# A change to a kernel

A Trainium2 kernel in Tile. Each change is traced through the code before it is run; then its result is given, and at the end why.

## The inputs

From the reference program:

~~~python
D_MODEL = 1024
BATCH = 1
SEQ = 512
DEPTH = 1
GLA_HEADS = 4
GLA_DK = 64
GLA_DV = 128
GLA_LOWRANK = 16
GLA_TAU = 16.0
GLA_CHUNK = 64
MOBA_HEADS = 8
MOBA_DH = 64
MOBA_BLOCK = 256
MOBA_TOPK = 3
MOBA_QCHUNK = 128
REL_BUCKETS = 32
REL_MAX_DIST = 128
MEM_LEN = 256
MEM_HEADS = 4
MEM_DH = 128
N_GROUPS = 4
EXPERTS_PER_GROUP = 8
N_EXPERTS = N_GROUPS * EXPERTS_PER_GROUP
TOPK_IN_GROUP = 2
D_EXPERT = 512
MOE_BLOCK = 128
EPS = 1e-6
GLA_QK = GLA_HEADS * GLA_DK
GLA_V = GLA_HEADS * GLA_DV
MOBA_W = MOBA_HEADS * MOBA_DH
MEM_W = MEM_HEADS * MEM_DH
IN_SPLITS = (GLA_QK, GLA_QK, GLA_V, GLA_V, GLA_LOWRANK, MOBA_W, MOBA_W, MOBA_W, D_MODEL, D_MODEL)
D_IN = sum(IN_SPLITS)
SPLIT_POINTS = tuple(sum(IN_SPLITS[:i + 1]) for i in range(len(IN_SPLITS) - 1))
kernel_name = 'hybrid_gla_moba_hmoe_block'
_drawn_inputs = setup_inputs
def setup_inputs(seed: int = 0) -> dict:
    key = jax.random.key(seed)
    ks = jax.random.split(key, 26)
    f32 = jnp.float32
    L = DEPTH
    def nrm(k, shape, scale):
        return jax.random.normal(k, shape, f32) * scale
    def gain(k, shape):
        return 1.0 + 0.02 * jax.random.normal(k, shape, f32)
    return {
        'x': nrm(ks[0], (BATCH, SEQ, D_MODEL), 1.0),
        'mem': nrm(ks[1], (BATCH, MEM_LEN, D_MODEL), 1.0),
        'g_mem': gain(ks[2], (D_MODEL,)),
        'rel_bias': nrm(ks[3], (REL_BUCKETS, MOBA_HEADS), 0.5),
        'g_mix': gain(ks[4], (L, D_MODEL)),
        'w_in': nrm(ks[5], (L, D_MODEL, D_IN), D_MODEL ** -0.5),
        'w_alpha_up': nrm(ks[6], (L, GLA_LOWRANK, GLA_QK), GLA_LOWRANK ** -0.5),
        'b_alpha': nrm(ks[7], (L, GLA_QK), 0.1),
        'g_gla_head': gain(ks[8], (L, GLA_HEADS, GLA_DV)),
        'w_proj_gla': nrm(ks[9], (L, GLA_V, D_MODEL), GLA_V ** -0.5),
        'w_proj_moba': nrm(ks[10], (L, MOBA_W, D_MODEL), MOBA_W ** -0.5),
        'w_out': nrm(ks[11], (L, D_MODEL, D_MODEL), D_MODEL ** -0.5),
        'g_cross': gain(ks[12], (L, D_MODEL)),
        'w_cq': nrm(ks[13], (L, D_MODEL, MEM_W), D_MODEL ** -0.5),
        'w_ckv': nrm(ks[14], (L, D_MODEL, 2 * MEM_W), D_MODEL ** -0.5),
        'w_co': nrm(ks[15], (L, MEM_W, D_MODEL), MEM_W ** -0.5),
        'g_moe': gain(ks[16], (L, D_MODEL)),
        'w_router_group': nrm(ks[17], (L, D_MODEL, N_GROUPS), D_MODEL ** -0.5),
        'b_router_group': nrm(ks[18], (L, N_GROUPS), 0.01),
        'w_router_expert': nrm(ks[19], (L, D_MODEL, N_EXPERTS), D_MODEL ** -0.5),
        'b_router_expert': nrm(ks[20], (L, N_EXPERTS), 0.01),
        'w_exp_gate': nrm(ks[21], (L, N_EXPERTS, D_MODEL, D_EXPERT), D_MODEL ** -0.5),
        'w_exp_up': nrm(ks[22], (L, N_EXPERTS, D_MODEL, D_EXPERT), D_MODEL ** -0.5),
        'w_exp_down': nrm(ks[23], (L, N_EXPERTS, D_EXPERT, D_MODEL), D_EXPERT ** -0.5),
        'g_final': gain(ks[24], (D_MODEL,)),
    }
def setup_inputs(seed=0):
    import zlib
    import numpy as np
    out = dict(_drawn_inputs(seed))
    spreads = {}
    factors = {'g_mem': 6.391,
     'g_gla_head': 3.826,
     'g_cross': 8.0,
     'b_router_group': 22.688,
     'b_router_expert': 26.8,
     'g_final': 8.145,
     'g_moe': 8.0}
    for name, (base, spread) in spreads.items():
        noise = np.random.default_rng([zlib.crc32(name.encode()), seed]).standard_normal(out[name].shape)
        drawn = base * np.exp(spread * noise) if base else spread * noise
        out[name] = __import__('jax').numpy.asarray(drawn.astype(out[name].dtype))
    for name, factor in factors.items():
        out[name] = (out[name] * factor).astype(out[name].dtype)
    return out
~~~

## The kernel

This version passes the check below. Parts that the changes do not touch are left out, as marked.

~~~python
import math
from contextlib import ExitStack
from itertools import islice
import numpy as np
import concourse.bass as bass
import concourse.tile as tile
from concourse import mybir
from concourse._compat import with_exitstack
F32 = mybir.dt.float32
F32R = mybir.dt.float32r
BF16 = mybir.dt.bfloat16
I16 = mybir.dt.int16
I32 = mybir.dt.int32
U8 = mybir.dt.uint8
U32 = mybir.dt.uint32
AF = mybir.ActivationFunctionType
ALU = mybir.AluOpType
AX = mybir.AxisListType
P = 128
T = 512
NT = T // P
D = 1024
KD = D // P
NE = 32
CAP = 64
ESTR = 512
NX = (2 * T) // CAP
MASKED = -1.0e30
LOWEST = -3.0e38
EPS = 1e-6
def _t5_buckets():
    n = np.arange(256)
    nf = np.maximum(n, 1).astype(np.float32)
    large = 16 + (np.log(nf / np.float32(16)) / np.float32(math.log(8.0)) * np.float32(16)).astype(np.int32)
    large = np.minimum(large, 31)
    return np.where(n < 16, n, large)
def _shape_constants():
    p = np.arange(P)
    tri = ((p[:, None] <= p[None, :]) & (p[:, None] // 64 == p[None, :] // 64)).astype(np.float32)
    upper = (p[:, None] < p[None, :]).astype(np.float32)
    jcode = np.array([ESTR * e + s for e in range(4) for s in range(CAP)], np.int16).view(np.float32)
    e512 = np.arange(NE, dtype=np.float32) * ESTR
    row = np.concatenate([jcode, e512, np.arange(NE, dtype=np.float32), np.arange(NX, dtype=np.float32)])
    keep = np.concatenate(
        [np.eye(P, dtype=np.float32), np.tile(row, (P, 1)), (p % CAP).astype(np.float32)[:, None]], axis=1
    )
    onehot = np.zeros((P, 256), np.float32)
    bucket = _t5_buckets()
    for u in range(256):
        onehot[bucket[255 - u], u] += 1.0
        onehot[31, u] -= 1.0
    early = np.concatenate([tri, upper, onehot], axis=1)
    return np.ascontiguousarray(keep), np.ascontiguousarray(early)
C_KEEP, C_EARLY = _shape_constants()
def bcast_rows(ap, n):
    return bass.AP(tensor=ap.tensor, offset=ap.offset, ap=[[0, P], [1, n]])
@with_exitstack
def block_kernel(ctx, tc, x, mem, g_mem, rel_bias, g_mix, w_in, w_alpha_up, b_alpha, g_gla_head, w_proj_gla,
                 w_proj_moba, w_out, g_cross, w_cq, w_ckv, w_co, g_moe, w_router_group, b_router_group,
                 w_router_expert, b_router_expert, w_exp_gate, w_exp_up, w_exp_down, g_final, c_keep, c_early,
                 out):
    nc = tc.nc
    V, S, G, PE, SY = nc.vector, nc.scalar, nc.gpsimd, nc.tensor, nc.sync
# ... lines 64 to 67 left out
    cp = ctx.enter_context(tc.tile_pool(name="cp", bufs=1))
    bp = ctx.enter_context(tc.tile_pool(name="bp", bufs=NB))
    mp = ctx.enter_context(tc.tile_pool(name="mp", bufs=MB))
    sp = ctx.enter_context(tc.tile_pool(name="sp", bufs=4))
    pp = ctx.enter_context(tc.tile_pool(name="pp", bufs=8, space=bass.MemoryType.PSUM))
    dp = ctx.enter_context(tc.tile_pool(name="dp", bufs=1, space=bass.MemoryType.DRAM))
    ctx.enter_context(tc.manual_schedule(engines=MANUAL))
    def blk(name, shape, dt=F32):
        return bp.tile([P] + list(shape), dt, tag="b", name=name)
    packed = []
    def med(name, shape, dt=F32, parts=P):
        if packed and name in ("oha", "hid"):
            return packed[0](shape)
        return mp.tile([parts] + list(shape), dt, tag="m", name=name)
    def small(name, shape, dt=F32):
        few = math.prod(shape) <= 8
        return sp.tile([P] + list(shape), dt, tag="few" if few else f"s_{name}", name=name, bufs=NS if few else 1)
    def ps(name, shape, parts=P):
        return pp.tile([parts] + list(shape), F32, tag="p", name=name)
    def cut(b):
        at = [0]
        def take(shape, dt=F32):
            size = math.prod(shape) * mybir.dt.size(dt) // 4
            o, at[0] = at[0], at[0] + size
            ap = b[:, o:at[0]]
            if dt != F32:
                ap = ap.bitcast(dt)
            return ap.rearrange("p (a b) -> p a b", b=shape[-1]) if len(shape) > 1 else ap
        return take
    def rows2(name, n, w=T, dt=F32):
        per = 1024 // w
        b = [blk(f"{name}{i}", [per, w], dt) for i in range(-(-n // per))]
        return [b[k // per][:, k % per, :] for k in range(n)]
    def hilo(name, n=KD, w=T):
        return rows2(name + "h", n, w, F32R), rows2(name + "l", n, w, F32R)
    def f(ap):
        return ap.bitcast(F32)
    def mm3(o, lh, ll, rh, rl, first, last):
        PE.matmul(o, lh, rh, start=first, stop=False)
        PE.matmul(o, lh, rl, start=False, stop=False)
        PE.matmul(o, ll, rh, start=False, stop=last)
    def mm(o, l, r, first=True, last=True, **kw):
        PE.matmul(o, l, r, start=first, stop=last, **kw)
    def tcol(t):
        return slice(t * P, (t + 1) * P)
    marks = set()
    def weave(main, fill):
        for req in main:
            if isinstance(req, str):
                while req not in marks:
                    next(fill)
            else:
                while req > 0:
                    step = next(fill, None)
                    if step is None:
                        break
                    req -= step
    def drain(*gens):
        for g in gens:
            for _ in g:
                pass
    def steps(g, n):
        for _ in range(n):
            next(g, None)
    def chain(*gens):
        for g in gens:
            yield from g
    plan, loaded, ready, used = [], [], [], [0]
    def wview(w):
        return w.rearrange("(k p) n -> p k n", p=P)
    def add_feat(w, c0, nt):
        for i in range(nt):
            plan.append((wview(w)[:, :, c0 + i * P:c0 + (i + 1) * P], KD, P))
    def add_rows(w, c0, n, kparts=(4, 4)):
        kk = 0
        for kn in kparts:
            plan.append((wview(w)[:, kk:kk + kn, c0:c0 + n], kn, n))
            kk += kn
# ... lines 146 to 166 left out
    for c in range(2):
        for q in range(2):
            plan.append((wview(w_co)[:, 2 * q:2 * q + 2, 512 * c:512 * c + 512], 2, 512))
    def split(hi, lo, src, eng=V):
        S.activation(hi, src, AF.Copy)
        eng.tensor_tensor(lo, src, f(hi), op=ALU.subtract)
    def wload(n):
        while len(loaded) < min(n, len(plan)):
            src, k, w = plan[len(loaded)]
            raw = blk("wraw", [k, w])
            SY.dma_start(raw, src)
            loaded.append(raw)
    def wsplit(n, eng=V):
        wload(n)
        while len(ready) < min(n, len(plan)):
            _, k, w = plan[len(ready)]
            hi, lo = blk("whi", [k, w], F32R), blk("wlo", [k, w], F32R)
            split(hi, lo, loaded[len(ready)], eng)
            ready.append((hi, lo))
    def wnext(k, n):
        i = used[0]
        assert plan[i][1:] == (k, n), (i, plan[i][1:], k, n)
        used[0] += 1
        wload(i + 1 + AHEAD)
        wsplit(i + 1 + SAHEAD)
        return ready[i]
    keep = cp.tile([P, C_KEEP.shape[1]], F32, name="keep")
    x_in = [blk(f"xi{t}", [D]) for t in range(NT)]
    g_row = bp.tile([1, D], F32, tag="b", name="g_row")
# ... lines 196 to 205 left out
    ident = keep[:, 0:128]
# ... lines 207 to 211 left out
    first, route = cut(blk("first", [D])), cut(blk("route", [D]))
# ... lines 213 to 220 left out
    neghalf = cp.tile([P, 4], F32, name="neghalf")
    ones_c = cp.tile([P, 1], BF16, name="ones_c")
# ... lines 223 to 230 left out
    def keep_warm(n):
        o = ps("warm", [P])
        for _ in range(n):
            mm(o, ones_b, ones_b)
# ... lines 235 to 238 left out
        g_ps = ps("gb_ps", [512])
# ... lines 240 to 255 left out
    def norm_rows(rows, gain):
        return scaled_rows(rows, rms_scale(rows), gain)
    def scaled_rows(rows, r, gain):
        xr = blk("xr", [D])
        V.scalar_tensor_tensor(xr, rows, r, gain, op0=ALU.mult, op1=ALU.mult)
        return xr
    class Feat:
        def __init__(self, name, n=KD, w=T):
            self.per = 1024 // w
            self.hb = [blk(f"{name}h{i}", [self.per, w], F32R) for i in range(n // self.per)]
            self.lb = [blk(f"{name}l{i}", [self.per, w], F32R) for i in range(n // self.per)]
            self.hi = [self.hb[k // self.per][:, k % self.per, :] for k in range(n)]
            self.lo = [self.lb[k // self.per][:, k % self.per, :] for k in range(n)]
        def put(self, k0, cols, src):
            parts = [((k0 + j) // self.per, src[:, j:j + self.per, :]) for j in range(0, src.shape[1], self.per)]
            for b, part in parts:
                S.activation(self.hb[b][:, :, cols], part, AF.Copy)
            for b, part in parts:
                V.tensor_tensor(self.lb[b][:, :, cols], part, f(self.hb[b][:, :, cols]), op=ALU.subtract)
    def to_feat(xr, dst, t, between=lambda: None):
        for h in range(2):
            if h:
                between()
            t_ps = ps("tps", [4, P])
            for j in range(4):
                PE.transpose(t_ps[:, j, :], xr[:, (4 * h + j) * P:(4 * h + j + 1) * P], ident)
            dst.put(4 * h, tcol(t), t_ps)
    def feat(o, wh, wl, xh, xl, us=0.65):
        nk = len(xh)
        for k in range(nk):
            mm3(o, wh[:, k, :], wl[:, k, :], xh[k], xl[k], k == 0, k == nk - 1)
            yield us
    def in_feat(n, evac, src, mark=None, w=T):
        for i in range(n):
            wh, wl = wnext(KD, P)
            o = ps("fo", [w])
            yield from feat(o, wh, wl, src.hi, src.lo, 0.65 * w / T)
            evac(i, o)
        marks.add(mark)
    def in_rows(n, evac, src, nt=NT, mark=None):
        acc = [ps(f"ro{t}", [n]) for t in range(nt)]
# ... lines 297 to 313 left out
    V.tensor_tensor_reduce(out=junk[:, 1], in0=x_in[0][:, 512:], in1=x_in[0][:, 512:], scale=1.0 / D, scalar=EPS,
                           op0=ALU.mult, op1=ALU.add, accum_out=ssq[:, 1:2])
# ... lines 316 to 332 left out
    used[0] = 5
# ... lines 334 to 365 left out
    tbd = dp.tile([8, P, 384], F32, name="tbd")
    tbias = []
    def load_bias():
        SY.dma_start(tbd, tb.rearrange("h (a u) -> h a u", a=1).to_broadcast([8, P, 384]))
        tbias.extend(rows2("tbias", 8, 256))
        tap = tbd[:, :, :]
        for h in range(8):
            SY.dma_start(tbias[h], bass.AP(tensor=tap.tensor, offset=tap.offset + 127 + P * 384 * h,
                                           ap=[[383, P], [1, 256]]))
    kmT, qmT, vm = [], [], []
    halves = slice(0, 64), slice(64, 128)
    def keys(i, o):
        hl = rows2(f"km{i}", 4, dt=F32R)
        for a, own in enumerate(halves):
# ... lines 380 to 383 left out
        for a, own in enumerate(halves):
# ... lines 385 to 388 left out
        for a, own in enumerate(halves):
# ... lines 390 to 393 left out
    def queries(i, o):
        rows = rows2(f"qm{i}", 2, dt=F32R)
        for a, own in enumerate(halves):
            S.activation(rows[a][own], o[own], AF.Copy, scale=0.125)
        for a, own in enumerate(halves):
            V.scalar_tensor_tensor(rows[a][halves[1 - a]], o[own], 0.125, f(rows[a][own]), op0=ALU.mult,
                                   op1=ALU.subtract)
            qmT.append(rows[a])
    def project():
        yield from in_feat(2, lambda i, o: S.activation(qk[2 + i], o, AF.Copy), hT)
        yield from in_feat(2, lambda i, o: S.activation(qk[i], o, AF.Copy, scale=0.125), hT, mark="qk")
        for j in range(2):
            yield from in_rows(256, lambda t, o: S.activation(vg[t][:, 256 * j:256 * j + 256], o, AF.Copy), hT)
        marks.add("v")
        yield from in_feat(4, keys, hT)
        yield from in_feat(4, queries, hT)
        vm.extend(rows2("vm", NT))
        for j in range(2):
            yield from in_rows(256, lambda t, o: S.activation(vm[t][:, 256 * j:256 * j + 256], o, AF.Copy), hT)
    gla_out = []
    def gla():
# ... lines 415 to 443 left out
        def c3(ap):
            return ap.rearrange("p (c t) -> p c t", t=64)
# ... lines 446 to 497 left out
        for t in range(NT):
            G.tensor_tensor(rg[t], rg[t], ghb, op=ALU.mult)
        def finish(t, ot):
            t_ps = ps("ogt", [4, P])
            for h in range(4):
                PE.transpose(t_ps[:, h, :], ot[:, h, :], ident)
            og.put(0, tcol(t), t_ps)
# ... lines 505 to 544 left out
    def gates():
        for z in (zg, zm):
            z.extend(rows2("z", 8))
            yield from in_feat(8, lambda i, o: S.activation(z[i], o, AF.Copy), hT)
    def moba():
        def scores(hp, i):
            L = (i + 1) * P
# ... lines 552 to 575 left out
        def normalise(i, res):
            for pr, sm in res:
                if i > 1:
                    V.tensor_tensor(sm[:, 0:1], sm[:, 0:1], sm[:, 1:2], op=ALU.add)
                ri = small("ri", [1])
                V.reciprocal(ri, sm[:, 0:1])
                V.tensor_scalar(pr[:, 0:(i + 1) * P], pr[:, 0:(i + 1) * P], ri, None, op0=ALU.mult)
        def transposed(i, res):
            pts = []
            for pr, _ in res:
                t_ps = ps("ptp", [i + 1, P])
                for j in range(i + 1):
                    PE.transpose(t_ps[:, j, :], pr[:, tcol(j)], ident)
                pt = med("pt", [i + 1, P])
                S.activation(pt, t_ps, AF.Copy)
                pts.append(pt)
            return pts
        def values(hp, i, pts, o_ps):
            for j in range(i + 1):
                for half in range(2):
                    h = 2 * hp + half
                    sl = slice(64 * half, 64 * half + 64)
                    mm(o_ps[sl, tcol(i)], vm[j][:, h * 64:(h + 1) * 64], pts[half][:, j, :], j == 0, j == i,
                       skip_group_check=True)
        items = [(hp, i) for hp in range(4) for i in range(NT)]
        prev, o_ps = None, {}
        def finish(hp, i, pts):
            if i == 0:
                o_ps[hp] = ps("mo_ps", [T])
            values(hp, i, pts, o_ps[hp])
            if i == NT - 1:
                split(om.hi[hp], om.lo[hp], o_ps[hp])
# ... lines 608 to 654 left out
    def out_half(c):
        wos = [wnext(2, 512) for q in range(4)]
        def part(o, t, ks):
            for k in ks:
                mm3(o, mT.hi[k][:, tcol(t)], mT.lo[k][:, tcol(t)], wos[k // 2][0][:, k % 2, :],
                    wos[k // 2][1][:, k % 2, :], k == 0, k == KD - 1)
# ... lines 661 to 689 left out
    def queries(h, o):
        split(qc[0][h], qc[1][h], o)
        if h == 1:
            S.activation(small("warm", [1]), neghalf[:, 0:1], AF.Exp)
        wsplit(used[0] + QW[h])
# ... lines 695 to 707 left out
    gcol = cp.tile([P, KD], F32, name="gcol")
# ... lines 709 to 714 left out
    gfeat = cp.tile([P, KD], F32, name="gfeat")
    V.tensor_copy(gfeat.rearrange("p (q j) -> p j q", j=2), gps2)
    V.tensor_tensor(wr, wr, gcol.rearrange("p (k a) -> p k a", a=1).to_broadcast([P, KD, 40]), op=ALU.mult)
    SC = 1.0 / math.sqrt(128.0)
# ... lines 719 to 723 left out
    def c_scores(t):
        sc_c[t] = [ps("cs_ps", [2, 256]) for hh in range(2)]
        for h in range(4):
            mm3(sc_c[t][h // 2][:, h % 2, :], qc[0][h][:, tcol(t)], qc[1][h][:, tcol(t)], kc[0][:, h, :], kc[1][:, h, :],
                True, True)
# ... lines 729 to 740 left out
    def c_normalise(t):
        for pr, sm in pr_c[t]:
            ri = small("ri2", [2])
            V.reciprocal(ri, sm)
            for a in range(2):
                V.tensor_scalar(pr[:, a, :], pr[:, a, :], ri[:, a:a + 1], None, op0=ALU.mult)
    def c_transpose(t):
        pt_c[t] = ptc = blk("ptc", [4, 2, P])
        for hh, (pr, _) in enumerate(pr_c.pop(t)):
            t_ps = ps("ptc_ps", [4, P])
            for a in range(2):
                for j in range(2):
                    PE.transpose(t_ps[:, 2 * a + j, :], pr[:, a, tcol(j)], ident)
            S.activation(ptc[:, 2 * hh:2 * hh + 2].rearrange("p a j q -> p (a j) q"), t_ps, AF.Copy)
    def c_values(t):
        ptc = pt_c.pop(t)
        o_ps = ps("co_ps", [4, P])
        for h in range(4):
            for j in range(2):
                mm(o_ps[:, h, :], vc[:, j, tcol(h)], ptc[:, h, j, :], j == 0, j == 1)
        oc[t] = med("och", [4, P], F32R), med("ocl", [4, P], F32R)
        split(*oc[t], o_ps)
# ... lines 763 to 775 left out
    def c_residual(t, c):
        xs = x_sb[t][:, 512 * c:512 * c + 512]
        V.tensor_tensor(xs, x2o.pop((t, c)), xs, op=ALU.add)
        junk = med("sqj", [512])
        S.activation(junk, xs, AF.Square, scale=1.0 / math.sqrt(D), accum_out=ssq[t][:, c:c + 1])
    def c_feat(t, h):
        t_ps = ps("hx_ps", [4, P])
        for j in range(4):
            PE.transpose(t_ps[:, j, :], x_sb[t][:, (4 * h + j) * P:(4 * h + j + 1) * P], ident)
        S.activation(hx[t][:, 4 * h:4 * h + 4, :], t_ps, AF.Copy)
    def c_logits(t):
        l_ps = ps("l_ps", [40])
        for k in range(KD):
            mm(l_ps, hx[t][:, k, :], wr[:, k, :], k == 0, k == KD - 1)
        V.scalar_tensor_tensor(lg[:, t, :], l_ps, r2[t], rbias, op0=ALU.mult, op1=ALU.add)
    def c_scale(t):
        ms = small("ms", [1])
        V.scalar_tensor_tensor(ms, ssq[t][:, 0:1], EPS, ssq[t][:, 1:2], op0=ALU.add, op1=ALU.add)
        r2[t] = small("rr", [1])
        G.tensor_tensor(r2[t], ms, neghalf[:, 0:1], op=ALU.pow)
    def paired(x):
        return x.rearrange("a (q p j) -> a q j p", p=P, j=2)
    def c_high(t):
        S.activation(xrh[t].rearrange("a (q j p) -> a q j p", p=P, j=2), paired(x_sb[t]), AF.Copy, scale=r2[t])
    def c_low(t):
        for q in range(KD // 2):
            h = slice(2 * q * P, 2 * (q + 1) * P)
            lo, hi = (x[t][:, h].rearrange("a (j p) -> a j p", j=2) for x in (xrl, xrh))
            V.scalar_tensor_tensor(lo, x_sb[t][:, h].rearrange("a (p j) -> a j p", j=2), r2[t], f(hi), op0=ALU.mult,
                                   op1=ALU.subtract)
    def load_gate_up(e):
        for q in range(4):
            for w in (w_exp_gate, w_exp_up):
                b = blk("we", [2, 512])
                SY.dma_start(b, wexp(w, e, 2 * q, 2 * q + 2))
                yield b
    def load_down(e):
        for q in range(4):
            b = blk("we", [D])
            SY.dma_start(b.rearrange("p (k n) -> p k n", k=1), wexp(w_exp_down, e, q, q + 1))
            yield b
    experts = [chain(load_gate_up(e), load_down(e)) for e in range(NE)]
    blocks = [[] for _ in range(NE)]
    eloads = [0]
    def eload(n):
        while eloads[0] < min(n, 12 * NE):
            e = eloads[0] // 12
            blocks[e].append(next(experts[e]))
            eloads[0] += 1
    def wexp(w, e, k0, k1):
        rows = w[0][e] if isinstance(e, int) else w[0][e].rearrange("a k n -> (a k) n")
        return rows[k0 * P:k1 * P, :].rearrange("(p k) n -> p k n", p=P)
    def rt(name, shape, dt=F32):
        return cp.tile([P] + list(shape), dt, name="rt_" + name)
    def bc(ap, shape):
        return ap.to_broadcast([P] + shape)
    gl = lg[:, :, 0:4]
    top = [route([NT, 8]) for i in range(3)]
    gm, m1, m2 = (m[:, :, 0:1] for m in top)
    OH = [route([NT, NE]) for i in range(2)]
    OHb = rt("OHb", [NT, NE], BF16)
    code = rt("code", [NT, 2])
    def first_max(i, vals, t):
        V.max(top[i][:, t, :], vals)
        at = small("at", [8], U32)
        V.max_index(at, top[i][:, t, :], vals)
        pos = small("pos", [1])
        V.tensor_copy(pos, at[:, 0:1])
        return pos
# ... lines 845 to 856 left out
    def c_code(t):
        rk_ps = ps("rk_ps", [NE])
        mm(rk_ps, ones_b, e4, True, False)
        for s in range(t):
            mm(rk_ps, ones_b, OHb[:, s, :], False, False)
        mm(rk_ps, upper, OHb[:, t, :], False, True)
        for i in range(2):
            junk = small("rkj", [NE])
            V.tensor_tensor_reduce(out=junk, in0=rk_ps, in1=OH[i][:, t, :], scale=1.0, scalar=0.0, op0=ALU.mult,
                                   op1=ALU.add, accum_out=code[:, t, i:i + 1])
    def tile_hots(oh, rel, t, ns, a=None):
        a = med("oha", [ns]) if a is None else a
        V.tensor_scalar(a, jc[:, 0:ns], rel[:, t, 0:1], None, op0=ALU.is_equal)
        V.scalar_tensor_tensor(oh[:, t, :], jc[:, 0:ns], rel[:, t, 1:2], a, op0=ALU.is_equal, op1=ALU.add)
    def c_gather_part(t, kk, q):
        for a in range(2):
            mm(g0[kk][:, a, :], (xrh, xrl)[q][t][:, tcol(2 * kk + a)], oh[:, t, :], t == 0 and a == 0 and q == 0,
               t == NT - 1 and q == 1, skip_group_check=True)
    def c_gather(t, kks=range(KD // 2)):
        for kk in kks:
            if t == 0:
                g0[kk] = ps("g_ps", [2, 4 * CAP])
            for q in range(2):
                if not (t == NT - 1 and q == 0):
                    c_gather_part(t, kk, q)
            if t == NT - 1:
                k = 2 * kk
                S.activation(xT[k], g0[kk][:, 0, :], AF.Copy, scale=gfeat[:, k:k + 1])
                V.tensor_scalar(xT[k + 1], g0[kk][:, 1, :], gfeat[:, k + 1:k + 2], None, op0=ALU.mult)
    ge, gs, ex, den = (route([NT, n]) for n in (4, 1, 1, 1))
    wts = rt("wts", [NT, 2])
    sid = rt("sid", [NE])
    cw = []
    def c_weights():
        V.tensor_tensor(ge, gl, bc(gm, [NT, 4]), op=ALU.subtract)
        V.tensor_tensor(ex, m2, m1, op=ALU.subtract)
        S.activation(ge, ge, AF.Exp)
        S.activation(ex, ex, AF.Exp)
        V.tensor_reduce(gs, ge, axis=AX.X, op=ALU.add)
        V.scalar_tensor_tensor(den, ex, 1.0, gs, op0=ALU.add, op1=ALU.mult)
        V.reciprocal(wts[:, :, 0:1], den)
        V.tensor_tensor(wts[:, :, 1:2], wts[:, :, 0:1], ex, op=ALU.mult)
        V.tensor_scalar(sid, e512, pslot, None, op0=ALU.add)
    def c_bcast():
        cw.extend((med("codes", [2, T], I16), blk("wts", [2, T])))
        for q, src in enumerate((code, wts)):
            for i in range(2):
                b_ps = ps("cb_ps", [T])
                for t in range(NT):
                    PE.transpose(b_ps[:, tcol(t)], bc(src[:, t, i:i + 1], [P]), ident)
                S.activation(cw[q][:, i, :], b_ps, AF.Copy)
                yield
    g0, oh = {}, blk("oh", [NT, 4 * CAP], F32R)
    xT = rows2("xT", KD, 4 * CAP)
# ... lines 911 to 920 left out
    wco.extend(wnext(2, 512) for _ in range(2))
# ... lines 922 to 926 left out
    wco.extend(wnext(2, 512) for _ in range(2))
# ... lines 928 to 978 left out
    def spill_list():
        ct_ps = ps("ct_ps", [NE])
        for t in range(NT):
            mm(ct_ps, ones_b, OHb[:, t, :], t == 0, t == NT - 1)
        extra = rt("extra", [NE])
        V.tensor_scalar(extra, ct_ps, float(CAP), None, op0=ALU.is_gt)
        for j in range(2, T // CAP):
            V.scalar_tensor_tensor(extra, ct_ps, float(CAP * j), extra, op0=ALU.is_gt, op1=ALU.add)
        yield
        cum = [rt(f"cum{i}", [NE]) for i in range(2)]
        V.tensor_copy(cum[0], extra)
        for j in range(5):
            src, dst, w = cum[j % 2], cum[(j + 1) % 2], 1 << j
            V.tensor_copy(dst[:, 0:w], src[:, 0:w])
            V.tensor_tensor(dst[:, w:NE], src[:, w:NE], src[:, 0:NE - w], op=ALU.add)
        cum = cum[1]
        yield
        le = med("le", [NX, NE])
        cum_b = bc(cum.rearrange("p (a n) -> p a n", a=1), [NX, NE])
        V.tensor_tensor(le, cum_b, bc(ix.rearrange("p (x a) -> p x a", a=1), [NX, NE]), op=ALU.is_le)
        xe = rt("xe", [NX])
        V.tensor_reduce(xe, le, axis=AX.X, op=ALU.add)
        yield
        V.tensor_tensor(le, cum_b, le, op=ALU.mult)
        xb = rt("xb", [NX])
        V.tensor_reduce(xb, le, axis=AX.X, op=ALU.max)
        yield
        V.tensor_tensor(xb, ix, xb, op=ALU.subtract)
        V.tensor_scalar(xb, xb, 1.0, float(CAP), op0=ALU.add, op1=ALU.mult)
        V.scalar_tensor_tensor(xb, xe, float(ESTR), xb, op0=ALU.mult, op1=ALU.add)
        xi = rt("xi", [1 + NX], I32)
        V.tensor_copy(xi[:, 0:1], cum[:, NE - 1:NE])
        V.tensor_scalar(xi[:, 1:1 + NX], xe, float(NE - 1), None, op0=ALU.min)
        spilled.extend((xi, xb))
    def group_hots(g):
        rel = small("rel", [NT, 2])
        V.tensor_scalar(rel, code, -float(4 * ESTR * g), None, op0=ALU.add)
        oh = blk("oh", [NT, 4 * CAP], F32R)
        for t in range(NT):
            tile_hots(oh, rel, t, 4 * CAP)
        return oh
    def gather(oh, xT, ns):
        for k in range(KD):
            o = ps("g_ps", [ns])
            for t in range(NT):
                for q, src in enumerate((xrh, xrl)):
                    mm(o, src[t][:, tcol(k)], oh[:, t, :], t == 0 and q == 0, t == NT - 1 and q == 1)
            S.activation(xT[k], o, AF.Copy, scale=gfeat[:, k:k + 1])
            yield
    def slot_rows(codes):
        ot = med("ot", [T], F32R)
        oa = ps("oa", [T])
        V.tensor_scalar(oa, cw[0][:, 0, :], codes, None, op0=ALU.is_equal)
        V.scalar_tensor_tensor(ot, cw[0][:, 1, :], codes, oa, op0=ALU.is_equal, op1=ALU.add)
        ws = small("ws", [2])
        for i in range(2):
            V.scalar_tensor_tensor(oa, cw[0][:, i, :], codes, cw[1][:, i, :], op0=ALU.is_equal, op1=ALU.mult,
                                   accum_out=ws[:, i:i + 1])
        V.tensor_tensor(ws[:, 0:1], ws[:, 0:1], ws[:, 1:2], op=ALU.add)
        return ot, ws
    def gate_up(g_ps, k, xk, w):
        for c in range(2):
            for q in range(2):
                mm(g_ps[64 * c:64 * c + 64, q, :], xk, w[2 * (k // 2) + q][:, k % 2, 256 * c:256 * c + 256],
                   k == 0 and q == 0, k == KD - 1, skip_group_check=True)
    def hidden(g_ps, ws):
        hid = med("hid", [4, P])
        row = hid[:, 0:2, :].rearrange("p a b -> p (a b)")
        S.activation(row, g_ps[:, 0, :], AF.Silu)
        V.scalar_tensor_tensor(row, row, ws[:, 0:1], g_ps[:, 1, :], op0=ALU.mult, op1=ALU.mult)
        return hid
    def hidden_t(hid):
        t_ps = ps("ht_ps", [2, P])
        for a in range(2):
            PE.transpose(t_ps[:, a, :], hid[:, a, :], ident)
        S.activation(hid[:, 2:4, :], t_ps, AF.Copy)
        return hid[:, 2:4, :]
    def down(hid_t, w):
        y_ps = [ps("y_ps", [512]) for c in range(2)]
        for ft in range(4):
            for c in range(2):
                mm(y_ps[c][64 * c:64 * c + 64], hid_t[:, ft % 2, 64 * (ft // 2):64 * (ft // 2) + 64],
                   w[8 + ft][:, 512 * c:512 * c + 512], ft == 0, ft == 3, skip_group_check=True)
        ys = [med("ys", [512], F32R) for c in range(2)]
        for c in range(2):
            ho, lo = slice(64 * c, 64 * c + 64), slice(64 - 64 * c, 128 - 64 * c)
            S.activation(ys[c][ho], y_ps[c][ho], AF.Copy)
            V.tensor_tensor(ys[c][lo], y_ps[c][ho], f(ys[c][ho]), op=ALU.subtract)
        return ys
    def combine(ot, ys):
        for t in range(NT):
            for c in range(2):
                o = ps("c_ps", [512])
                mm(o, ot[:, tcol(t)], ys[c])
                xs = x_sb[t][:, 512 * c:512 * c + 512]
                V.tensor_tensor(xs, o, xs, op=ALU.add)
                yield t, c
    def overflow(xi, xb):
        n_extra = nc.values_load(xi[0:1, 0:1], min_val=0, max_val=NX - 1,
                                 skip_runtime_bounds_check_because="2 T assignments fill fewer than NX whole blocks")
        with tc.For_i(0, n_extra, 1, iteration_sync='staggered') as i:
            e = nc.sync.value_load(xi[0:1, bass.ds(i + 1, 1)], min_val=0, max_val=NE - 1)
            packed.append(cut(blk("loop", [D])))
            w = list(load_gate_up(bass.ds(e, 1)))
            base = small("base", [1])
            V.tensor_copy(base, xb[:, bass.ds(i, 1)])
            rel = small("relx", [NT, 2])
            V.tensor_scalar(rel, code, base, None, op0=ALU.subtract)
            codes = small("codes", [1])
            V.tensor_tensor(codes, pslot, base, op=ALU.add)
            oh, part, xT = blk("oh", [NT, CAP], F32R), med("oha", [CAP]), rows2("xT", KD, CAP)
            for t in range(NT):
                tile_hots(oh, rel, t, CAP, part)
            drain(gather(oh, xT, CAP))
            ot, ws = slot_rows(codes)
            g_ps = ps("gu_ps", [2, 256])
            for k in range(KD):
                gate_up(g_ps, k, xT[k], w)
            w += load_down(bass.ds(e, 1))
            drain(combine(ot, down(hidden_t(hidden(g_ps, ws)), w)))
            packed.clear()
    acc = {}
    def x_half(t, c):
        return x_sb[t][:, 512 * c:512 * c + 512]
    def preload(parts):
        for t, c in parts:
            acc[t, c] = ps("c_ps", [512])
            mm(acc[t, c], ident, x_half(t, c), True, False)
    bcast, slot, spill = c_bcast(), None, spill_list()
    comb, gat = iter(()), iter(())
    xT_next, oh_next = None, None
    for e in range(NE):
        w = blocks[e]
        if e == SPILL_AT:
            drain(comb)
            eload(12 * e + PRE[4])
            overflow(*spilled)
        eload(12 * e + 12 + PRE[3 if e < 4 else 5][e % 4])
        if e % 4 == 0 and e:
            xT = xT_next
        g_ps = ps("gu_ps", [2, 256])
        s0 = (e % 4) * CAP
        for k in range(KD):
            gate_up(g_ps, k, xT[k][:, s0:s0 + CAP], w)
            if e == 0 and k >= BC_AT:
                next(bcast, None)
                if k == BC_AT + 3:
                    slot = slot_rows(sid[:, 0:1])
            if e == NE - 1:
                steps(comb, LAST_COMB[k])
            elif k >= KD - COMB[e % 4][0]:
                next(comb, None)
        if e % 4 == GAT_AT and e + 4 - GAT_AT < NE:
            xT_next = rows2("xT", KD, 4 * CAP)
            gat = gather(oh_next, xT_next, 4 * CAP)
        hid = hidden(g_ps, slot[1])
        last = iter(PRELOAD if e == NE - 1 else ())
        if e == NE - 1:
            drain(comb)
        steps(comb, COMB[e % 4][1])
        preload(islice(last, LAST_PRE[0]))
        steps(gat, GATS[e % 4][0])
        hid_t = hidden_t(hid)
        drain(comb)
        preload(islice(last, LAST_PRE[1]))
        steps(gat, GATS[e % 4][1])
        ot = slot[0]
        if e + 1 < NE:
            slot = slot_rows(sid[:, e + 1:e + 2])
        ys = down(hid_t, w)
        preload(last)
        comb = combine(ot, ys)
        if e % 4 == OH_AT and e + 4 - OH_AT < NE:
            oh_next = group_hots(e // 4 + 1)
        if e >= 4:
            next(spill, None)
    gf = blk("gf", [D])
    SY.dma_start(gf, bcast_rows(g_final, D))
    x3, ssq = {}, [small("ss2", [2]) for t in range(NT)]
    def last_product(t, c):
        o = acc.get((t, c)) or ps("c_ps", [512])
        mm(o, ot[:, tcol(t)], ys[c], (t, c) not in acc)
        x3[t, c] = o
    def last_sum(t, c):
        if (t, c) not in acc:
            xs = x_half(t, c)
            V.tensor_tensor(xs, x3[t, c], xs, op=ALU.add)
            x3[t, c] = xs
    def square(t, c):
        S.activation(blk("sqj", [512]), x3[t, c], AF.Square, scale=1.0 / math.sqrt(D), accum_out=ssq[t][:, c:c + 1])
    def scale(t):
        ms = small("ms", [1])
        V.scalar_tensor_tensor(ms, ssq[t][:, 0:1], EPS, ssq[t][:, 1:2], op0=ALU.add, op1=ALU.add)
        r = small("rr", [1])
        G.tensor_tensor(r, ms, neghalf[:, 0:1], op=ALU.pow)
        return r
    def finish(t, c, r):
        gain = gf[:, 512 * c:512 * c + 512]
        o = xg.get((t, c))
        if o:
            S.activation(o, o, AF.Copy, scale=r)
        else:
            o = blk("xo", [512])
            V.scalar_tensor_tensor(o, x3[t, c], r, gain, op0=ALU.mult, op1=ALU.mult)
        SY.dma_start(out[tcol(t), 512 * c:512 * c + 512], o)
    xg = {}
    for c in range(2):
# ... lines 1186 to 1210 left out
    for t in (2, 3):
        for c in range(2):
            finish(t, c, r[t])
OH_AT, GAT_AT, GATS = 1, 2, ((0, 0), (0, 0), (2, 2), (2, 2))
COMB = ((3, 3), (3, 3), (5, 2), (5, 2))
LAST_COMB, LAST_PRE = (0, 0, 2, 2, 2, 2, 0, 0), (1, 1)
PRELOAD = (0, 0), (0, 1), (1, 0), (1, 1)
ON_POOL = ()
MEM_AT, WOS = (0, 1), {5: 4, 6: 4}
LATE = [], [], range(4)
BC_AT = 2
GF = (2.0, 8.0)
KDUP = "SV"
QW = (0, 3, 4, 4)
NB = 48
WARM = (14, 12)
SPILL_AT = 28
AHEAD, SAHEAD = 4, 2
FILL = (4, 3), (5, 3), (5, 4), (5, 4)
MANUAL = None
PRE = (8, 16, 16, (22, 20, 18, 16), 12, (15, 15, 15, 13))
MB = 6
NS = 24
_INS = ['x', 'mem', 'g_mem', 'rel_bias', 'g_mix', 'w_in', 'w_alpha_up', 'b_alpha', 'g_gla_head', 'w_proj_gla',
        'w_proj_moba', 'w_out', 'g_cross', 'w_cq', 'w_ckv', 'w_co', 'g_moe', 'w_router_group', 'b_router_group',
        'w_router_expert', 'b_router_expert', 'w_exp_gate', 'w_exp_up', 'w_exp_down', 'g_final']
_OUTS = [((1, 512, 1024), 'float32')]
def kernel(**inputs):
    import concourse.bacc as _bacc
    import concourse.tile as _tile
    from concourse.bass_utils import run_bass_kernel_spmd as _run
    nc = _bacc.Bacc("TRN2", target_bir_lowering=False, num_devices=1)
    arrays, args = {}, []
    named = [(name, np.ascontiguousarray(inputs[name])) for name in _INS]
    for name, a in named + [("c_keep", C_KEEP), ("c_early", C_EARLY)]:
        arrays[f"in_{name}_dram"] = a
        args.append(nc.dram_tensor(f"in_{name}_dram", a.shape, mybir.dt.from_np(a.dtype), kind="ExternalInput").ap())
    for i, (shape, dtype) in enumerate(_OUTS):
        dt = mybir.dt.from_np(np.dtype(dtype))
        args.append(nc.dram_tensor(f"out_{i}_dram", shape, dt, kind="ExternalOutput").ap())
    with _tile.TileContext(nc) as tc:
# ... lines 1252 to 1255 left out
~~~

## The check

Each version is built for the chip and then run in the instruction-level simulator with its race detector on. The run must end, and the outputs must be finite and agree with the reference within bounds. A version can fail by a data race, a semaphore race, a deadlock, NaN or inf, wrong values, a read of memory that it has not written, or a refusal by the build. The simulator fills memory that was never written with NaN and refuses most reads of bytes that still belong to an earlier tile. Tile gives a tile its slot at its first write; tiles of one tag take their slots in the order in which the code first writes them, while other ready work may be reordered; a deadlock over slots is found when the kernel is built.

## Change 1, to the kernel above

~~~diff
--- before.py
+++ after.py
@@ -42,7 +42,7 @@
     e512 = np.arange(NE, dtype=np.float32) * ESTR
     row = np.concatenate([jcode, e512, np.arange(NE, dtype=np.float32), np.arange(NX, dtype=np.float32)])
     keep = np.concatenate(
-        [np.eye(P, dtype=np.float32), np.tile(row, (P, 1)), (p % CAP).astype(np.float32)[:, None]], axis=1
+        [np.eye(P, dtype=np.float32), np.tile(row, (P, 1)), (ESTR * (p // CAP) + p % CAP).astype(np.float32)[:, None]], axis=1
     )
     onehot = np.zeros((P, 256), np.float32)
     bucket = _t5_buckets()
@@ -74,10 +74,7 @@
     ctx.enter_context(tc.manual_schedule(engines=MANUAL))
     def blk(name, shape, dt=F32):
         return bp.tile([P] + list(shape), dt, tag="b", name=name)
-    packed = []
     def med(name, shape, dt=F32, parts=P):
-        if packed and name in ("oha", "hid"):
-            return packed[0](shape)
         return mp.tile([parts] + list(shape), dt, tag="m", name=name)
     def small(name, shape, dt=F32):
         few = math.prod(shape) <= 8
@@ -803,24 +800,32 @@
             lo, hi = (x[t][:, h].rearrange("a (j p) -> a j p", j=2) for x in (xrl, xrh))
             V.scalar_tensor_tensor(lo, x_sb[t][:, h].rearrange("a (p j) -> a j p", j=2), r2[t], f(hi), op0=ALU.mult,
                                    op1=ALU.subtract)
-    def load_gate_up(e):
+    def load_gate_up(e, to=None):
+        for i, (q, w) in enumerate((q, w) for q in range(4) for w in (w_exp_gate, w_exp_up)):
+            b = to[i % len(to)] if to else blk("we", [2, 512])
+            SY.dma_start(b, wexp(w, e, 2 * q, 2 * q + 2))
+            yield b
+    def load_down(e, to=None):
         for q in range(4):
-            for w in (w_exp_gate, w_exp_up):
-                b = blk("we", [2, 512])
-                SY.dma_start(b, wexp(w, e, 2 * q, 2 * q + 2))
-                yield b
-    def load_down(e):
-        for q in range(4):
-            b = blk("we", [D])
+            b = to[q % len(to)].rearrange("p k n -> p (k n)") if to else blk("we", [D])
             SY.dma_start(b.rearrange("p (k n) -> p k n", k=1), wexp(w_exp_down, e, q, q + 1))
             yield b
-    experts = [chain(load_gate_up(e), load_down(e)) for e in range(NE)]
     blocks = [[] for _ in range(NE)]
     eloads = [0]
+    def load_pairs():
+        for p in range(NE // 2):
+            pair = 2 * p, 2 * p + 1
+            for loads, n in ((load_gate_up, 2), (load_down, 1)):
+                each = [loads(e) for e in pair]
+                for q in range(4):
+                    for e, load in zip(pair, each):
+                        for b in islice(load, n):
+                            blocks[e].append(b)
+                            yield
+    pair_loads = load_pairs()
     def eload(n):
         while eloads[0] < min(n, 12 * NE):
-            e = eloads[0] // 12
-            blocks[e].append(next(experts[e]))
+            next(pair_loads)
             eloads[0] += 1
     def wexp(w, e, k0, k1):
         rows = w[0][e] if isinstance(e, int) else w[0][e].rearrange("a k n -> (a k) n")
@@ -1025,51 +1030,51 @@
                     mm(o, src[t][:, tcol(k)], oh[:, t, :], t == 0 and q == 0, t == NT - 1 and q == 1)
             S.activation(xT[k], o, AF.Copy, scale=gfeat[:, k:k + 1])
             yield
-    def slot_rows(codes):
-        ot = med("ot", [T], F32R)
-        oa = ps("oa", [T])
-        V.tensor_scalar(oa, cw[0][:, 0, :], codes, None, op0=ALU.is_equal)
-        V.scalar_tensor_tensor(ot, cw[0][:, 1, :], codes, oa, op0=ALU.is_equal, op1=ALU.add)
-        ws = small("ws", [2])
-        for i in range(2):
-            V.scalar_tensor_tensor(oa, cw[0][:, i, :], codes, cw[1][:, i, :], op0=ALU.is_equal, op1=ALU.mult,
+    def slot_rows(codes, n=P, oa=None):
+        ot, oa = med("ot", [T], F32R)[0:n], (med("oa", [T]) if oa is None else oa)[0:n]
+        c0, c1 = (cw[0][0:n, i, :] for i in range(2))
+        V.tensor_scalar(oa, c0, codes, None, op0=ALU.is_equal)
+        V.scalar_tensor_tensor(ot, c1, codes, oa, op0=ALU.is_equal, op1=ALU.add)
+        ws = small("ws", [2])[0:n]
+        for i, c in enumerate((c0, c1)):
+            V.scalar_tensor_tensor(oa, c, codes, cw[1][0:n, i, :], op0=ALU.is_equal, op1=ALU.mult,
                                    accum_out=ws[:, i:i + 1])
         V.tensor_tensor(ws[:, 0:1], ws[:, 0:1], ws[:, 1:2], op=ALU.add)
         return ot, ws
-    def gate_up(g_ps, k, xk, w):
+    def gate_up(gu, k, xk, ws):
+        for q in range(2):
+            for x, w, own in zip(xk, ws, halves):
+                mm(gu[q][own], x, w[2 * (k // 2) + q][:, k % 2, :], k == 0, k == KD - 1, skip_group_check=True)
+    def hidden(gu, ws, n=P, hid=None):
+        hid = (med("hid", [4, P]) if hid is None else hid)[0:n]
+        row = hid.rearrange("p a b -> p (a b)")
+        S.activation(row, gu[0][0:n], AF.Silu)
+        V.scalar_tensor_tensor(row, row, ws[:, 0:1], gu[1][0:n], op0=ALU.mult, op1=ALU.mult)
+        return hid
+    def hidden_t(hid, n=P):
+        t_ps = ps("ht_ps", [4, n])
+        for a in range(4):
+            PE.transpose(t_ps[:, a, :], hid[:, a, :], ident[0:n, 0:n])
+        hid_t = med("hid_t", [4, n])
+        S.activation(hid_t, t_ps, AF.Copy)
+        return hid_t
+    def down(y_ps, hid_t, ft, ws):
         for c in range(2):
-            for q in range(2):
-                mm(g_ps[64 * c:64 * c + 64, q, :], xk, w[2 * (k // 2) + q][:, k % 2, 256 * c:256 * c + 256],
-                   k == 0 and q == 0, k == KD - 1, skip_group_check=True)
-    def hidden(g_ps, ws):
-        hid = med("hid", [4, P])
-        row = hid[:, 0:2, :].rearrange("p a b -> p (a b)")
-        S.activation(row, g_ps[:, 0, :], AF.Silu)
-        V.scalar_tensor_tensor(row, row, ws[:, 0:1], g_ps[:, 1, :], op0=ALU.mult, op1=ALU.mult)
-        return hid
-    def hidden_t(hid):
-        t_ps = ps("ht_ps", [2, P])
-        for a in range(2):
-            PE.transpose(t_ps[:, a, :], hid[:, a, :], ident)
-        S.activation(hid[:, 2:4, :], t_ps, AF.Copy)
-        return hid[:, 2:4, :]
-    def down(hid_t, w):
-        y_ps = [ps("y_ps", [512]) for c in range(2)]
-        for ft in range(4):
-            for c in range(2):
-                mm(y_ps[c][64 * c:64 * c + 64], hid_t[:, ft % 2, 64 * (ft // 2):64 * (ft // 2) + 64],
-                   w[8 + ft][:, 512 * c:512 * c + 512], ft == 0, ft == 3, skip_group_check=True)
-        ys = [med("ys", [512], F32R) for c in range(2)]
-        for c in range(2):
-            ho, lo = slice(64 * c, 64 * c + 64), slice(64 - 64 * c, 128 - 64 * c)
-            S.activation(ys[c][ho], y_ps[c][ho], AF.Copy)
-            V.tensor_tensor(ys[c][lo], y_ps[c][ho], f(ys[c][ho]), op=ALU.subtract)
-        return ys
+            for i, (w, own) in enumerate(zip(ws, halves)):
+                mm(y_ps[c][own], hid_t[:, ft, 64 * i:64 * i + 64], w[8 + ft][:, 512 * c:512 * c + 512], ft == 0,
+                   ft == 3, skip_group_check=True)
+    def rows_hilo(y, n=P, parts=None):
+        parts = [a[0:n] for a in parts or (med("yh", [512], F32R), med("yl", [512], F32R))]
+        split(*parts, y[0:n])
+        return parts
+    def product(o, ot, t, y, first=True):
+        for i in range(2):
+            mm(o, ot[:, tcol(t)], y[i], first and i == 0, i == 1)
     def combine(ot, ys):
         for t in range(NT):
-            for c in range(2):
+            for c, y in ys.items():
                 o = ps("c_ps", [512])
-                mm(o, ot[:, tcol(t)], ys[c])
+                product(o, ot, t, y)
                 xs = x_sb[t][:, 512 * c:512 * c + 512]
                 V.tensor_tensor(xs, o, xs, op=ALU.add)
                 yield t, c
@@ -1078,25 +1083,33 @@
                                  skip_runtime_bounds_check_because="2 T assignments fill fewer than NX whole blocks")
         with tc.For_i(0, n_extra, 1, iteration_sync='staggered') as i:
             e = nc.sync.value_load(xi[0:1, bass.ds(i + 1, 1)], min_val=0, max_val=NE - 1)
-            packed.append(cut(blk("loop", [D])))
-            w = list(load_gate_up(bass.ds(e, 1)))
             base = small("base", [1])
             V.tensor_copy(base, xb[:, bass.ds(i, 1)])
             rel = small("relx", [NT, 2])
             V.tensor_scalar(rel, code, base, None, op0=ALU.subtract)
             codes = small("codes", [1])
             V.tensor_tensor(codes, pslot, base, op=ALU.add)
-            oh, part, xT = blk("oh", [NT, CAP], F32R), med("oha", [CAP]), rows2("xT", KD, CAP)
+            take, take2 = cut(blk("loop", [D])), cut(blk("loop2", [D]))
+            oh, part, oa = blk("oh", [NT, CAP], F32R), take([CAP]), take([T])
+            xT, hid = take2([KD, CAP]), take2([4, P])
+            xT = [xT[:, k, :] for k in range(KD)]
             for t in range(NT):
                 tile_hots(oh, rel, t, CAP, part)
             drain(gather(oh, xT, CAP))
-            ot, ws = slot_rows(codes)
-            g_ps = ps("gu_ps", [2, 256])
-            for k in range(KD):
-                gate_up(g_ps, k, xT[k], w)
-            w += load_down(bass.ds(e, 1))
-            drain(combine(ot, down(hidden_t(hidden(g_ps, ws)), w)))
-            packed.clear()
+            ot, ws = slot_rows(codes[0:CAP], CAP, oa)
+            to = [blk("we", [2, 512]) for q in range(4)]
+            gu, load = [ps("gu_ps", [512]) for q in range(2)], load_gate_up(bass.ds(e, 1), to)
+            for j in range(4):
+                w = list(islice(load, 2))
+                for k in (2 * j, 2 * j + 1):
+                    gate_up(gu, k, xT[k:k + 1], [{2 * j + q: w[q] for q in range(2)}])
+            hid_t = hidden_t(hidden(gu, ws, CAP, hid), CAP)
+            y_ps, load = [ps("y_ps", [512]) for c in range(2)], load_down(bass.ds(e, 1), to)
+            for ft in range(4):
+                down(y_ps, hid_t, ft, [{8 + ft: next(load)}])
+            parts = med("yh", [512], F32R), med("yl", [512], F32R)
+            for c in range(2):
+                drain(combine(ot, {c: rows_hilo(y_ps[c], CAP, parts)}))
     acc = {}
     def x_half(t, c):
         return x_sb[t][:, 512 * c:512 * c + 512]
@@ -1104,60 +1117,65 @@
         for t, c in parts:
             acc[t, c] = ps("c_ps", [512])
             mm(acc[t, c], ident, x_half(t, c), True, False)
+    NP = NE // 2
     bcast, slot, spill = c_bcast(), None, spill_list()
     comb, gat = iter(()), iter(())
-    xT_next, oh_next = None, None
-    for e in range(NE):
-        w = blocks[e]
-        if e == SPILL_AT:
-            drain(comb)
-            eload(12 * e + PRE[4])
+    xT_next = None
+    for p in range(NP):
+        w = blocks[2 * p:2 * p + 2]
+        used = 24 * p
+        if p == NP - 1:
+            eload(12 * NE)
             overflow(*spilled)
-        eload(12 * e + 12 + PRE[3 if e < 4 else 5][e % 4])
-        if e % 4 == 0 and e:
+        eload(used + DEPTH)
+        if p % 2 == 0 and p:
             xT = xT_next
-        g_ps = ps("gu_ps", [2, 256])
-        s0 = (e % 4) * CAP
+        gu = [ps("gu_ps", [512]) for q in range(2)]
+        s0 = (p % 2) * P
         for k in range(KD):
-            gate_up(g_ps, k, xT[k][:, s0:s0 + CAP], w)
-            if e == 0 and k >= BC_AT:
+            gate_up(gu, k, [xT[k][:, s0 + CAP * i:s0 + CAP * i + CAP] for i in range(2)], w)
+            if k % 2:
+                eload(used + DEPTH + 2 * (k + 1))
+            if p == 0 and k >= BC_AT:
                 next(bcast, None)
                 if k == BC_AT + 3:
                     slot = slot_rows(sid[:, 0:1])
-            if e == NE - 1:
+                    oh_next = group_hots(1)
+            if p == NP - 1:
                 steps(comb, LAST_COMB[k])
-            elif k >= KD - COMB[e % 4][0]:
-                next(comb, None)
-        if e % 4 == GAT_AT and e + 4 - GAT_AT < NE:
+        if p % 2 == 0 and p + 2 < NP:
             xT_next = rows2("xT", KD, 4 * CAP)
             gat = gather(oh_next, xT_next, 4 * CAP)
-        hid = hidden(g_ps, slot[1])
-        last = iter(PRELOAD if e == NE - 1 else ())
-        if e == NE - 1:
-            drain(comb)
-        steps(comb, COMB[e % 4][1])
-        preload(islice(last, LAST_PRE[0]))
-        steps(gat, GATS[e % 4][0])
+        hid = hidden(gu, slot[1])
+        last = iter(PRELOAD if p == NP - 1 else ())
+        gs = 4 if p + 2 < NP else 0
+        steps(gat, min(gs, 1))
+        steps(comb, 2 if gs else 4)
         hid_t = hidden_t(hid)
+        for i in range(3):
+            steps(gat, min(gs, 1))
+            steps(comb, 2)
         drain(comb)
-        preload(islice(last, LAST_PRE[1]))
-        steps(gat, GATS[e % 4][1])
         ot = slot[0]
-        if e + 1 < NE:
-            slot = slot_rows(sid[:, e + 1:e + 2])
-        ys = down(hid_t, w)
-        preload(last)
+        if p + 1 < NP:
+            slot = slot_rows(sid[:, 2 * p + 2:2 * p + 3])
+        if p % 2 and p + 3 < NP:
+            oh_next = group_hots((p + 3) // 2)
+        if p >= 2:
+            next(spill, None)
+        y_ps = [ps("y_ps", [512]) for c in range(2)]
+        for ft in range(4):
+            down(y_ps, hid_t, ft, w)
+            eload(used + DEPTH + 16 + 2 * (ft + 1))
+            preload(islice(last, 1))
+        ys = {c: rows_hilo(y_ps[c]) for c in range(2)}
         comb = combine(ot, ys)
-        if e % 4 == OH_AT and e + 4 - OH_AT < NE:
-            oh_next = group_hots(e // 4 + 1)
-        if e >= 4:
-            next(spill, None)
     gf = blk("gf", [D])
     SY.dma_start(gf, bcast_rows(g_final, D))
     x3, ssq = {}, [small("ss2", [2]) for t in range(NT)]
     def last_product(t, c):
         o = acc.get((t, c)) or ps("c_ps", [512])
-        mm(o, ot[:, tcol(t)], ys[c], (t, c) not in acc)
+        product(o, ot, t, ys[c], (t, c) not in acc)
         x3[t, c] = o
     def last_sum(t, c):
         if (t, c) not in acc:
@@ -1211,9 +1229,7 @@
     for t in (2, 3):
         for c in range(2):
             finish(t, c, r[t])
-OH_AT, GAT_AT, GATS = 1, 2, ((0, 0), (0, 0), (2, 2), (2, 2))
-COMB = ((3, 3), (3, 3), (5, 2), (5, 2))
-LAST_COMB, LAST_PRE = (0, 0, 2, 2, 2, 2, 0, 0), (1, 1)
+LAST_COMB = (0, 0, 0, 2, 0, 2, 0, 0)
 PRELOAD = (0, 0), (0, 1), (1, 0), (1, 1)
 ON_POOL = ()
 MEM_AT, WOS = (0, 1), {5: 4, 6: 4}
@@ -1224,12 +1240,12 @@
 QW = (0, 3, 4, 4)
 NB = 48
 WARM = (14, 12)
-SPILL_AT = 28
+DEPTH = 30
 AHEAD, SAHEAD = 4, 2
 FILL = (4, 3), (5, 3), (5, 4), (5, 4)
 MANUAL = None
-PRE = (8, 16, 16, (22, 20, 18, 16), 12, (15, 15, 15, 13))
-MB = 6
+PRE = (8, 16, 16)
+MB = 13
 NS = 24
 _INS = ['x', 'mem', 'g_mem', 'rel_bias', 'g_mix', 'w_in', 'w_alpha_up', 'b_alpha', 'g_gla_head', 'w_proj_gla',
         'w_proj_moba', 'w_out', 'g_cross', 'w_cq', 'w_ckv', 'w_co', 'g_moe', 'w_router_group', 'b_router_group',
@@ -1239,7 +1255,7 @@
     import concourse.bacc as _bacc
     import concourse.tile as _tile
     from concourse.bass_utils import run_bass_kernel_spmd as _run
-    nc = _bacc.Bacc("TRN2", target_bir_lowering=False, num_devices=1)
+    nc = _bacc.Bacc("TRN2", target_bir_lowering=False, num_devices=1, dynamic_dma_scratch_size=1024)
     arrays, args = {}, []
     named = [(name, np.ascontiguousarray(inputs[name])) for name in _INS]
     for name, a in named + [("c_keep", C_KEEP), ("c_early", C_EARLY)]:
~~~

### Trace

1. The hunks, in order.
- `_shape_constants`: the last `keep` column becomes `ESTR * (p // CAP) + p % CAP`; the shape stays.
- `packed` goes; `med` always takes tag "m".
- `load_gate_up` and `load_down` gain `to`; `load_pairs` fills `blocks` in pair order through tag "b".
- `slot_rows` moves `oa` from PSUM to SBUF; `gate_up`, `hidden`, `hidden_t` and `down` are rewritten for two experts on 64 partitions each; `rows_hilo` and `product` are new; `combine` takes a dict.
- `overflow` works on 64 partitions with four reused weight tiles.
- The main loop has 16 pairs; the tail calls `product`.
- Constants: `DEPTH=30`, `MB=13`, `LAST_COMB`, three `PRE` entries, DMA scratch 1024.

2. Slot codes. `sid = e512 + pslot`. For column `2p`, partitions 0-63 hold 512·2p+s, and partitions 64-127 hold 512·2p+512+s, which is expert 2p+1. At p=15 the top value is 31·512+63=15935, which fits int16. The overflow uses `codes[0:CAP]`, where `pslot` is still s. The codes match.

3. Load order. For one pair, `load_gate_up` runs four times over two experts by twos: 16 yields. `load_down` then gives 8. Sixteen pairs make 384 = 12·NE, so `next(pair_loads)` never runs out. Each expert's list is gate0, up0, gate1, up1, ..., then four downs at indices 8-11. `w[2 * (k // 2) + q]` and `w[8 + ft]` select these correctly. `islice` takes exactly n items and drops none.

4. Does `used = 24 * p` break anything? It rebinds the list that `wnext` reads by closure. The printed `wnext` calls and `queries` all come before the loop, and `overflow` and the printed tail never read it. It is harmless there.

5. Matmuls. `gu[q]` is [128,512] f32, one bank. `xk` has 64 columns, so the outputs lie on partitions 0-63 and 64-127, each with its own `start` at k=0. The Trainium skill's PSUM page puts the zero region at bank × written quadrants, so neither start clears the other half. Each half has one group per bank. `down` has the same shape: `hid_t[:, ft, 64*i:64*i+64]` against a [128,512] block. Hidden column 128·ft+r meets down row 128·ft+r, because `hid_t[:, a, :]` is the transpose of `hid[:, a, :]`. All 512 gate columns come from one bank, and all 512 up columns from another.

6. Product. `rows_hilo` writes hi on Scalar, then lo on Vector from one PSUM input and one SBUF input, both starting at partition 0. The second reads the first's result, so their reads of the bank are ordered. `product` starts only at i=0 and accumulates at i=1; after `preload`, first is False and the sum continues on x. The value is ot·(hi+lo), as before with hi and lo stacked on the partitions.

7. Generators. At p=0, `next(bcast)` at k=2,3,4,5 performs all four activations, and `slot_rows` follows at k=5, so `cw` is complete. `gather` gets 4 steps at p=0 and 4 at p=1: all eight k are written before p=2 sets `xT = xT_next`. The last is p=12 (group 7), finished at p=13 since 15<16, read from p=14. `group_hots` runs at odd p through 11 with (p+3)//2=7, feeding p=12. `comb` takes 2+3·2=8 steps; in the last pair it takes 4 in the k loop and then 4 more. `preload` at p=15 follows `drain(comb)`, so it reads a finished x. The spill list starts at p=2 and is finished before p=15.

8. Tag "b", 48 slots. Can a needed tile queue behind a load that cannot get a slot? The tightest place is `xT_next` at even p, because its gather precedes the `down` that frees more weights. Loads stand at 24p+46 and gate/up has released 24p+16: 30 live. The others are x_sb 4, xrh 4, xrl 4, wts 1, xT 2 and oh_next 1, which is 16. The four gather steps of an even p write only the first of `xT_next`'s two blocks, so the total is 47, which fits. This takes x_sb, xrh and xrl as one block per token tile, and `route` and `first` as dead by then; `c_route` and the setup of `ones_b` are partly left out.

9. Other points for "b". At the start of odd p: 30 + 13 + xT 2 + xT_next 1 + oh 1 = 47. After k=1 the loop asks for four more loads, and k=0,1 release four. In `down`, each ft releases two and asks for two. At odd p the new `oh` follows both the whole gather and the gate/up, so xT and the old oh are gone. No cycle appears. At p=15, loads already reached 384 (336+54 requested): 24 weights + 13 + xT 2 = 39, and the overflow takes loop, loop2, oh and four `we`: 46.

10. Tag "m", 13 slots. Entering a pair: codes, ot, previous ot, four ys = 7; hid and hid_t make 9, and `le` may make 10. After `drain(comb)`, the next ot, oa and ys fit. The overflow no longer drains `comb` first: 7 held plus ot, hid_t, yh, yl = 11. The deferred additions to `x_sb` commute with the loop's additions, and Tile orders the accesses.

11. PSUM, 8 slots. The last pair holds y_ps 2 and preloads 4. Four more products can take the rest once `rows_hilo` releases y_ps. In the overflow, y_ps 2 and one c_ps coexist after gu is freed. No hold-and-wait cycle shows.

12. Overflow data. `take` uses 64+512=576 of 1024 words; `take2` uses 512+512=1024. j=2 rewrites `to[0]` and `to[1]` after the gate_up of j=0, whose reads Tile tracks; the down loads reuse them likewise. Only partitions 0-63 of gu and y_ps are written, and the reads are `[0:n]` with n=64. The transpose uses `ident[0:64, 0:64]` and gives [128,64]. Both SBUF inputs of every printed Vector operation start at partition 0, so the staggered loop meets no mixed-quadrant operation.

13. Space. Tag "b" is 48·4096=196608 B and unchanged. Tag "m" grows from 6·2048=12288 to 13·2048=26624, by 14336. Scratch falls from 16384 to 1024, releasing 15360. The remainder for `cp` and `sp` goes from about 3,900 B (229376−16384−208896, roughly) to about 5,000 B (229376−1024−223232, roughly). No new `cp` tile or `small` tag appears, so it fits. The small scratch serves only GpSimd-issued DMAs; every printed DMA is issued from `SY`. The left-out lines of `kernel` and setup cannot be checked for this.

14. Forecast. No certain fault was found. The riskiest new access is the first write of `xT_next` at even p, closed by `eload(used + DEPTH + 2 * (k + 1))`, which leaves 30 weights and 47 live blocks. Two more long-lived blocks in the hidden setup would turn that into a build-time deadlock. Otherwise the version should pass.

Verdict before the run: it passes the check (chance of passing: 77 in 100).

### Result

The version passed the check. It also gave the right result on a Trainium2 chip.

## Why change 1 passed

A near version deadlocked:

~~~text
DeadlockException: Deadlock detected!
Tile oh_8119 (needed by I-8092, BassTileLoopBlock from kernel.py::1085) is waiting for a slot of tag 'b' of pool 'bp' (bufs=44); only 39 of that tag's slots are held (by we_7937, we_7939, we_7941, we_7943, we_7953, we_7955, we_7957, we_7959, we_7969, we_7971, we_7973, we_7975, we_7985, we_7987, we_7989, we_7991, we_8049, we_8051, we_8057, we_8059, we_8065, we_8067, we_8073, we_8075, wts_5018, x0_3020, x1_3021, x2_3022, x3_3023, xT0_7595, xT1_7596, xrh0_4067, xrh1_4068, xrh2_4069, xrh3_4070, xrl0_4071, xrl1_4072, xrl2_4073, xrl3_4074), but this control-flow block can't start until as many are f [cut]
[cut]
~~~

From that version to this one (the hunks that bear on the fault; 3 others are left out):

~~~diff
--- before.py
+++ after.py
@@ -801,13 +801,12 @@
             V.scalar_tensor_tensor(lo, x_sb[t][:, h].rearrange("a (p j) -> a j p", j=2), r2[t], f(hi), op0=ALU.mult,
                                    op1=ALU.subtract)
-    def load_gate_up(e):
+    def load_gate_up(e, to=None):
+        for i, (q, w) in enumerate((q, w) for q in range(4) for w in (w_exp_gate, w_exp_up)):
+            b = to[i % len(to)] if to else blk("we", [2, 512])
+            SY.dma_start(b, wexp(w, e, 2 * q, 2 * q + 2))
+            yield b
+    def load_down(e, to=None):
         for q in range(4):
-            for w in (w_exp_gate, w_exp_up):
-                b = blk("we", [2, 512])
-                SY.dma_start(b, wexp(w, e, 2 * q, 2 * q + 2))
-                yield b
-    def load_down(e):
-        for q in range(4):
-            b = blk("we", [D])
+            b = to[q % len(to)].rearrange("p k n -> p (k n)") if to else blk("we", [D])
             SY.dma_start(b.rearrange("p (k n) -> p k n", k=1), wexp(w_exp_down, e, q, q + 1))
             yield b
@@ -1091,21 +1090,25 @@
             codes = small("codes", [1])
             V.tensor_tensor(codes, pslot, base, op=ALU.add)
-            oh, part, xT = blk("oh", [NT, CAP], F32R), med("oha", [CAP]), rows2("xT", KD, CAP)
+            take, take2 = cut(blk("loop", [D])), cut(blk("loop2", [D]))
+            oh, part, oa = blk("oh", [NT, CAP], F32R), take([CAP]), take([T])
+            xT, hid = take2([KD, CAP]), take2([4, P])
+            xT = [xT[:, k, :] for k in range(KD)]
             for t in range(NT):
                 tile_hots(oh, rel, t, CAP, part)
             drain(gather(oh, xT, CAP))
-            ot, ws = slot_rows(codes[0:CAP], CAP)
-            gu, w, load = [ps("gu_ps", [512]) for q in range(2)], [], load_gate_up(bass.ds(e, 1))
-            for k in range(KD):
-                if k % 2 == 0:
-                    w.extend(islice(load, 2))
-                gate_up(gu, k, xT[k:k + 1], [w])
-            hid_t = hidden_t(hidden(gu, ws, CAP), CAP)
-            y_ps, load = [ps("y_ps", [512]) for c in range(2)], load_down(bass.ds(e, 1))
+            ot, ws = slot_rows(codes[0:CAP], CAP, oa)
+            to = [blk("we", [2, 512]) for q in range(4)]
+            gu, load = [ps("gu_ps", [512]) for q in range(2)], load_gate_up(bass.ds(e, 1), to)
+            for j in range(4):
+                w = list(islice(load, 2))
+                for k in (2 * j, 2 * j + 1):
+                    gate_up(gu, k, xT[k:k + 1], [{2 * j + q: w[q] for q in range(2)}])
+            hid_t = hidden_t(hidden(gu, ws, CAP, hid), CAP)
+            y_ps, load = [ps("y_ps", [512]) for c in range(2)], load_down(bass.ds(e, 1), to)
             for ft in range(4):
-                w.extend(islice(load, 1))
-                down(y_ps, hid_t, ft, [w])
+                down(y_ps, hid_t, ft, [{8 + ft: next(load)}])
+            parts = med("yh", [512], F32R), med("yl", [512], F32R)
             for c in range(2):
-                drain(combine(ot, {c: rows_hilo(y_ps[c], CAP)}))
+                drain(combine(ot, {c: rows_hilo(y_ps[c], CAP, parts)}))
     acc = {}
     def x_half(t, c):
@@ -1236,12 +1239,12 @@
 KDUP = "SV"
 QW = (0, 3, 4, 4)
-NB = 44
+NB = 48
 WARM = (14, 12)
-DEPTH = 24
+DEPTH = 30
 AHEAD, SAHEAD = 4, 2
 FILL = (4, 3), (5, 3), (5, 4), (5, 4)
 MANUAL = None
 PRE = (8, 16, 16)
-MB = 21
+MB = 13
 NS = 24
 _INS = ['x', 'mem', 'g_mem', 'rel_bias', 'g_mix', 'w_in', 'w_alpha_up', 'b_alpha', 'g_gla_head', 'w_proj_gla',
~~~

The demand that failed in the near version is that of the spill loop inside the last pair. The message gives the rule: a control-flow block cannot start until enough slots of the tag are free.

It lists 39 held slots of tag 'b': 24 `we`, four each of x, xrh and xrl, two xT and `wts`. `bufs=44` left five. The near loop asked for `oh`, one block through `rows2("xT", KD, CAP)` (16 rows of 64 columns fit in one block), and eight gate/up and four down tiles, fourteen first writes in all. The block needed more than five, since five were free and it still could not start. Nothing later could help, since the 24 held weights are read only after the loop.

The passing version fixes the demand at seven: `cut(blk("loop", [D]))`, `cut(blk("loop2", [D]))`, `oh` and `to = [blk("we", [2, 512]) for q in range(4)]`. `b = to[i % len(to)]` and `to[q % len(to)]` reuse the four tiles for all twelve loads. The same 39 plus seven is 46, under `NB = 48`. The four added blocks cost 16384 bytes, exactly what `MB` 21 to 13 returns. `NB = 48` with the old loop was not run.

The trace in hindsight. The forecast was right. Step 9 decided it: "24 weights + 13 + xT 2 = 39", then 46 with the overflow. The message lists the same 39 holders. Step 14 names the first write of `xT_next` as riskiest, but the near run broke at the loop block instead, which step 9 had closed. Steps 8 and 13 leaned on left-out setup: dead `route` and `first` blocks, and no DMA needing the larger scratch. The simulator pass settles the slot and space doubts for this build; the chip run gave the right result with the small scratch.

To carry over. When a change alters the tiles of a Tile loop block or the prefetch held across it, take each tag of which the block uses no more tiles than `bufs`, as 'b' here, add the slots held at its entry to the block's own demand and compare with `bufs`. Tiles whose readers are kept behind the loop, as `tc.manual_schedule` with `MANUAL = None` keeps them in this kernel, cannot free a slot for it.
